# A change to a kernel

A Trainium2 kernel in Tile. Each change is traced through the code before it is run; then its result is given, and at the end why.

## The inputs

From the reference program:

~~~python
D_MODEL = 2048
BATCH = 1
SEQ = 256
DEPTH = 1
D_MIX = D_MODEL
A_HEADS = 4
A_HEAD_DIM = 128
A_VDIM = 2 * A_HEAD_DIM
A_WIDTH = A_HEADS * A_VDIM
Q_BLOCK = 128
M_HEADS = 4
M_QK_DIM = 128
M_VDIM = 256
M_WIDTH = M_HEADS * M_VDIM
M_CHUNK = 128
CONV_K = 4
GATE_CAP = 15.0
D_FF = 256 * ((8 * D_MODEL // 3 + 255) // 256)
EPS = 1e-6
SPLIT_SIZES = [
    A_HEADS * 2 * A_HEAD_DIM,
    A_HEADS * 2 * A_HEAD_DIM,
    A_WIDTH,
    M_HEADS * M_QK_DIM,
    M_HEADS * M_QK_DIM,
    M_WIDTH,
    M_WIDTH,
    M_HEADS,
    M_HEADS,
]
N_IN = sum(SPLIT_SIZES)
kernel_name = 'hymba_style_diffattn_mlstm_macaron'
_drawn_inputs = setup_inputs
def setup_inputs(seed: int = 0) -> dict:
    key = jax.random.key(seed)
    ks = jax.random.split(key, 24)
    f32 = jnp.float32
    def nrm(k, shape, scale):
        return jax.random.normal(k, shape, f32) * scale
    def gain(k, shape):
        return 1.0 + 0.02 * jax.random.normal(k, shape, f32)
    f_bias = jnp.linspace(3.0, 6.0, M_HEADS, dtype=f32)[None, :] + nrm(ks[13], (DEPTH, M_HEADS), 0.1)
    return {
        'x': nrm(ks[0], (BATCH, SEQ, D_MODEL), 1.0),
        'ffn1_norm': gain(ks[1], (DEPTH, D_MODEL)),
        'ffn1_w_gate': nrm(ks[2], (DEPTH, D_MODEL, D_FF), D_MODEL ** -0.5),
        'ffn1_w_up': nrm(ks[3], (DEPTH, D_MODEL, D_FF), D_MODEL ** -0.5),
        'ffn1_w_down': nrm(ks[4], (DEPTH, D_FF, D_MODEL), D_FF ** -0.5),
        'mix_norm': gain(ks[5], (DEPTH, D_MODEL)),
        'w_in': nrm(ks[6], (DEPTH, D_MODEL, N_IN), D_MODEL ** -0.5),
        'lam_q1': nrm(ks[7], (DEPTH, A_HEAD_DIM), 0.1),
        'lam_k1': nrm(ks[8], (DEPTH, A_HEAD_DIM), 0.1),
        'lam_q2': nrm(ks[9], (DEPTH, A_HEAD_DIM), 0.1),
        'lam_k2': nrm(ks[10], (DEPTH, A_HEAD_DIM), 0.1),
        'attn_head_norm': gain(ks[11], (DEPTH, A_HEADS, A_VDIM)),
        'conv_w': nrm(ks[12], (DEPTH, CONV_K, 1, 2 * M_HEADS * M_QK_DIM), CONV_K ** -0.5),
        'conv_b': nrm(ks[14], (DEPTH, 2 * M_HEADS * M_QK_DIM), 0.01),
        'b_igate': nrm(ks[15], (DEPTH, M_HEADS), 0.1),
        'b_fgate': f_bias,
        'mlstm_head_norm': gain(ks[16], (DEPTH, M_HEADS, M_VDIM)),
        'w_out': nrm(ks[17], (DEPTH, D_MIX, D_MODEL), D_MIX ** -0.5),
        'ffn2_norm': gain(ks[18], (DEPTH, D_MODEL)),
        'ffn2_w_gate': nrm(ks[19], (DEPTH, D_MODEL, D_FF), D_MODEL ** -0.5),
        'ffn2_w_up': nrm(ks[20], (DEPTH, D_MODEL, D_FF), D_MODEL ** -0.5),
        'ffn2_w_down': nrm(ks[21], (DEPTH, D_FF, D_MODEL), D_FF ** -0.5),
        'final_norm': gain(ks[22], (D_MODEL,)),
    }
def setup_inputs(seed=0):
    import zlib
    import numpy as np
    out = dict(_drawn_inputs(seed))
    spreads = {}
    factors = {'ffn1_norm': 5.133,
     'mix_norm': 2.869,
     'lam_k1': 3.802,
     'lam_q2': 3.709,
     'attn_head_norm': 142.518,
     'conv_b': 64.0,
     'b_igate': 200.0,
     'mlstm_head_norm': 188.994,
     'ffn2_norm': 28.343,
     'final_norm': 22.564}
    for name, (base, spread) in spreads.items():
        noise = np.random.default_rng([zlib.crc32(name.encode()), seed]).standard_normal(out[name].shape)
        drawn = base * np.exp(spread * noise) if base else spread * noise
        out[name] = __import__('jax').numpy.asarray(drawn.astype(out[name].dtype))
    for name, factor in factors.items():
        out[name] = (out[name] * factor).astype(out[name].dtype)
    return out
~~~

## The kernel

This version passes the check below. Parts that the changes do not touch are left out, as marked.

~~~python
import functools
import math
from contextlib import ExitStack
import concourse.bass as bass
import concourse.tile as tile
from concourse import mybir
from concourse._compat import with_exitstack
F32 = mybir.dt.float32
F32R = mybir.dt.float32r
BF16 = mybir.dt.bfloat16
AF = mybir.ActivationFunctionType
ALU = mybir.AluOpType
AX = mybir.AxisListType
PSUM = bass.MemoryType.PSUM
P = 128
D = 2048
S = 256
NT = S // P
KD = D // P
F = 5632
KF = F // P
CW = 512
NH = 4
DK = 128
VD = 256
EPS = 1e-6
CAP = 15.0
LAM_INIT = 0.8 - 0.6 * math.exp(0.0)
NEG = -1.0e30
UK = 2
NP = 4
PARTS = (4, 4, 3)
LK = 4
AHEAD = 400
XLATE = 75
WARM = 10
FLUSH = 3
G_FFN1, G_MIX, G_FFN2, G_CW, G_CB, G_ATT, G_ML = 0, 16, 32, 48, 80, 88, 96
N_PAR = 104
@with_exitstack
def tile_trunk_layer(ctx: ExitStack, tc: tile.TileContext, x, xt, par, bias_if, lamv, fnorm,
                     wg1, wu1, wd1, wqk0, wqk1, wqk2, win, wout, wg2, wu2, wd2, out):
    nc = tc.nc
    const = ctx.enter_context(tc.tile_pool(name="const", bufs=1))
    big = ctx.enter_context(tc.tile_pool(name="big", bufs=1))
    slots = ctx.enter_context(tc.tile_pool(name="slots", bufs=22))
    work = ctx.enter_context(tc.tile_pool(name="work", bufs=8))
    wr = ctx.enter_context(tc.tile_pool(name="wr", bufs=4))
    wrp = ctx.enter_context(tc.tile_pool(name="wrp", bufs=3))
    wsp = ctx.enter_context(tc.tile_pool(name="wsp", bufs=4))
    small = ctx.enter_context(tc.tile_pool(name="small", bufs=2))
    ps_acc = ctx.enter_context(tc.tile_pool(name="ps_acc", bufs=6, space=PSUM))
    ps_tr = ctx.enter_context(tc.tile_pool(name="ps_tr", bufs=2, space=PSUM))
    wqk = [wqk0, wqk1, wqk2]
    uid = [0]
    def nm(s):
        uid[0] += 1
        return f"{s}_{uid[0]}"
    prm = const.tile([P, N_PAR], F32, name="prm")
    nc.scalar.dma_start(prm, par)
    zeros = work.tile([P, CW], BF16, tag="w", name="zeros")
    nc.vector.memset(zeros, 0.0)
    touch = const.tile([1, 2], F32, name="touch")
    nc.vector.memset(touch, 0.0)
    nc.scalar.copy(touch[:, 0:1], touch[:, 1:2])
    warm = ps_tr.tile([P, CW], F32, tag="tr", name="warm")
    for _ in range(WARM):
        nc.tensor.matmul(warm, zeros[:, 0:P], zeros, start=True, stop=True)
    ident = const.tile([P, P], F32, name="ident")
    nc.gpsimd.memset(ident, 0.0)
    nc.gpsimd.affine_select(out=ident, in_=ident, compare_op=ALU.not_equal, fill=1.0, base=0,
                            pattern=[[-1, P]], channel_multiplier=1)
    ones = const.tile([P, P], F32, name="ones")
    nc.gpsimd.memset(ones, 1.0)
    upper = const.tile([P, P], F32, name="upper")
    nc.gpsimd.affine_select(out=upper, in_=ones, compare_op=ALU.is_ge, fill=0.0, base=0,
                            pattern=[[1, P]], channel_multiplier=-1)
    mhalf = const.tile([P, 8], F32, name="mhalf")
    nc.gpsimd.memset(mhalf, -0.5)
    ident_b = const.tile([P, P], BF16, name="ident_b")
    nc.vector.tensor_copy(ident_b, ident)
    mask_qk = const.tile([P, P], BF16, name="mask_qk")
# ... lines 83 to 85 left out
    mask_kq = const.tile([P, P], BF16, name="mask_kq")
# ... lines 87 to 89 left out
    nsel = const.tile([NH, NH, P], F32, name="nsel")
    nc.vector.tensor_scalar(nsel, ident[0:NH, 0:NH].unsqueeze(2).to_broadcast([NH, NH, P]),
                            -1.0, None, op0=ALU.mult)
    xres = big.tile([P, NT, D], F32, name="xres")
    def split_gain(src, gcol, hi, lo):
        nc.scalar.activation(hi, src, AF.Copy, scale=prm[:, gcol:gcol + 1])
        nc.vector.scalar_tensor_tensor(lo, src, prm[:, gcol:gcol + 1], hi.bitcast(F32),
                                       op0=ALU.mult, op1=ALU.subtract)
    def split(src, hi, lo):
        nc.scalar.copy(hi, src)
        nc.vector.tensor_tensor(out=lo, in0=src, in1=hi.bitcast(F32), op=ALU.subtract)
    def pair_tiles(pool, tag, shape):
        return (pool.tile(shape, F32R, tag=tag + "h", name=nm(tag + "h")),
                pool.tile(shape, F32R, tag=tag + "l", name=nm(tag + "l")))
    def load_w(src, pieces):
        raw = wr.tile([P, LK, src.shape[2]], F32, tag="raw", name=nm("raw"))
        with tc.high_priority(offset=AHEAD):
            o = 0
            for n in pieces:
                nc.sync.dma_start(raw[:, o:o + n, :], src[:, o:o + n, :])
                o += n
        return raw
    def split_w(raw, pieces):
        hi, lo = pair_tiles(wsp, "w", list(raw.shape))
        with tc.high_priority(offset=AHEAD):
            o = 0
            for n in pieces:
                split(raw[:, o:o + n, :], hi[:, o:o + n, :], lo[:, o:o + n, :])
                o += n
        return hi, lo
    def mm3(acc, lh, ll, rh, rl, first, last, on=False):
        nc.tensor.matmul(acc, lh, rh, start=first, stop=False, skip_group_check=on)
        nc.tensor.matmul(acc, lh, rl, start=False, stop=False, skip_group_check=on)
        nc.tensor.matmul(acc, ll, rh, start=False, stop=last, skip_group_check=on)
    def halves(xp, k, hb):
        if ("pair", k // 2) in xp:
            xh, xl = xp["pair", k // 2]
            i = 2 * (k % 2) + hb
            return xh[:, i, :], xl[:, i, :]
        xh, xl = xp[k // 4]
        sl = slice(hb * P, (hb + 1) * P)
        return xh[:, k % 4, sl], xl[:, k % 4, sl]
    pending = []
    def flush():
        for f in pending:
            f()
        pending.clear()
    def linear(xp, w, nk, last_units=1, ahead=None, in_pieces=False, w0=0):
        n = w.shape[3]
        accs = [ps_acc.tile([P, CW], F32, tag="acc", name=nm("acc"))[:, 0:n] for _ in range(NT)]
        def products(hb, u, rh, rl):
            for t in range(UK):
                k = u * UK + t
                mm3(accs[hb], *halves(xp, k, hb), rh[:, t, :], rl[:, t, :], k == 0, k == nk - 1)
        nu = nk // UK
        tail = []
        for u in range(nu):
            if u == FLUSH:
                flush()
            if ahead is not None and u % 2 == 0:
                ahead(u)
                ahead(u + 1)
            o = u * UK % LK
            if o == 0:
                raw = load_w(w[w0 + u * UK // LK],
                             (LK,) if not in_pieces else (UK, UK) if u else (1, 1, UK))
            rh, rl = split_w(raw[:, o:o + UK, :], (1, 1) if u == 0 and in_pieces else (UK,))
            products(0, u, rh, rl)
            if u < nu - last_units:
                products(1, u, rh, rl)
            else:
                tail.append((u, rh, rl))
        for t in tail:
            products(1, *t)
        return accs
    def rsq(ssum, n, div, name):
        v = small.tile([P, n], F32, tag="rsq_v", name=nm("rsqv"))
        nc.vector.tensor_scalar(v, ssum, 1.0 / div, EPS, op0=ALU.mult, op1=ALU.add)
        r = small.tile([P, n], F32, tag=name, name=nm(name))
        nc.gpsimd.tensor_tensor(out=r, in0=v, in1=mhalf[:, 0:n], op=ALU.pow)
        return r
    def square_sum(src, acc, scale=1.0):
        j = small.tile([P, CW], BF16, tag="junk", name=nm("junk"), bufs=1)
        nc.scalar.activation(j[:, 0:src.shape[-1]], src, AF.Square, scale=scale, accum_out=acc)
    def finish_norm(parts):
        tot = small.tile([P, NT], F32, tag="tot", name=nm("tot"))
        nc.vector.tensor_reduce(out=tot, in_=parts, axis=AX.X, op=ALU.add)
        return rsq(tot, NT, float(D), "rstd")
    def chunk_to_xt(c, gbase, xp, pairs=False):
        if not pairs:
            hi, lo = (slots.tile([P, 4, S], F32R, tag="s", name=nm("xt")) for _ in range(2))
            xp[c] = (hi, lo)
        for j in range(0, 4, 2):
            tr = ps_tr.tile([P, 2, S], F32, tag="tr", name=nm("tr"))
# ... lines 184 to 196 left out
    A1, B1, A2, B2, S1, S2, S3, S4 = range(8)
    def gained(src, gcol):
        g = slots.tile([P, 8, P], F32, tag="s", name=nm("xg"))
        for i in range(2):
            nc.scalar.activation(g[:, 2 * i:2 * i + 2, :].rearrange("p a b -> p (a b)"), src[:, i, :],
                                 AF.Copy, scale=prm[:, gcol + i:gcol + i + 1])
        return g
    def sum_tiles(xp, pair):
        xp["pair", pair] = tuple(slots.tile([P, 8, P], F32R, tag="s", name=nm("xs")) for _ in range(2))
        return xp["pair", pair]
    def sums(g):
        for o, a, b, op in ((S1, B1, B2, ALU.subtract), (S3, A1, B1, ALU.subtract),
                            (S2, S1, A1, ALU.subtract), (S4, A2, S2, ALU.add)):
            nc.vector.tensor_tensor(out=g[:, o, :], in0=g[:, a, :], in1=g[:, b, :], op=op)
    def residual(accs, c, scale, parts):
        for hb in range(NT):
            xs = xres[:, hb, c * CW:(c + 1) * CW]
            nc.vector.scalar_tensor_tensor(xs, accs[hb], scale, xs, op0=ALU.mult, op1=ALU.add)
            if parts is not None:
                square_sum(xs, parts[:, hb, c:c + 1])
    def hid_transposes(hs, hi, lo):
        for j in range(0, 4, 2):
            tr = ps_tr.tile([P, 2, S], F32, tag="tr", name=nm("tr"))
            for i in range(2):
                for hb in range(NT):
                    nc.tensor.transpose(tr[:, i, hb * P:(hb + 1) * P],
                                        hs[hb][:, (j + i) * P:(j + i + 1) * P], ident)
            split(tr, hi[:, j:j + 2, :], lo[:, j:j + 2, :])
    def wk(name):
        return work.tile([P, CW], F32, tag="w", name=nm(name))
    def gate(src, r):
        s = wk("sg")
        nc.scalar.activation(s, src, AF.Silu, scale=r)
        return s
    def gated(src, r, s):
        h = wk("hv")
        nc.vector.scalar_tensor_tensor(h, src, r, s, op0=ALU.mult, op1=ALU.mult)
        return h
    def soon(extra=40):
        return tc.high_priority(offset=AHEAD + extra)
    def paired(xp, wa, wb, nk, after_a):
        def bank():
            return ps_acc.tile([P, CW], F32, tag="acc", name=nm("acc"))
        def prod(acc, x, xi, w, wi, first, last, on=False):
            mm3(acc, x[0][:, xi, :], x[1][:, xi, :], w[0][:, wi, :], w[1][:, wi, :], first, last, on)
        def part(src, dst, i):
            split(src, dst[0][:, i, :], dst[1][:, i, :])
        def plain(w, k, accs, firsts, lasts, ons, hbs=(0, 1)):
            raw = wrp.tile([P, UK, CW], F32, tag="rawp", name=nm("rawp"))
            with tc.high_priority(offset=AHEAD):
                nc.sync.dma_start(raw, w[k // LK][:, k % LK:k % LK + UK, :])
            rh, rl = split_w(raw, (UK,))
            for hb in hbs:
                for t in range(UK):
                    mm3(accs[hb], *halves(xp, k + t, hb), rh[:, t, :], rl[:, t, :],
                        firsts[hb] and t == 0, lasts and t == UK - 1, ons[hb])
        raws = []
        n11, n21, p1, p7, p5, p6 = (bank() for _ in range(6))
        last = NP - 1
        late = None
        def late_p6(j, w, i):
            prod(p6, xp["pair", j], S2, w, i, j == 0, j == last)
        for j in range(NP):
            if j == 1:
                flush()
            x, k = xp["pair", j], 2 * j
            plain(wa, 2 * NP + k, (n11, n21), (j == 0,) * 2, False, (False,) * 2)
            raw = wr.tile([P, 4, CW], F32, tag="raw", name=nm("raw"))
            raws.append(raw)
            with tc.high_priority(offset=AHEAD):
                nc.sync.dma_start(raw[:, 0:2, :], wa[k // LK][:, k % LK:k % LK + 2, :])
                nc.sync.dma_start(raw[:, 2:4, :], wb[k // LK][:, k % LK:k % LK + 2, :])
                e = pair_tiles(wsp, "w", [P, 2, CW])
                part(raw[:, 0, :], e, 0)
                if late is not None:
                    part(late[:, 0, :], e, 1)
                    nc.gpsimd.dma_start(late[:, 0, :], late[:, 1, :], accum_op=ALU.add)
                nc.vector.tensor_tensor(out=raw[:, 0:4:2, :], in0=raw[:, 0:4:3, :],
                                        in1=raw[:, 2:3, :].to_broadcast([P, 2, CW]), op=ALU.add)
                f = pair_tiles(wsp, "w", [P, 2, CW])
                split(raw[:, 0:4:2, :], *f)
                nc.vector.tensor_tensor(out=raw[:, 0, :], in0=raw[:, 0, :], in1=raw[:, 3, :], op=ALU.add)
            prod(p1, x, A1, e, 0, j == 0, j == last)
            if late is not None:
                late_p6(j - 1, e, 1)
            prod(p7, x, S3, f, 1, j == 0, j == last)
            prod(p5, x, S1, f, 0, j == 0, j == last)
            late = raw
        with tc.high_priority(offset=AHEAD):
            e = pair_tiles(wsp, "w", [P, 2, CW])
            part(late[:, 0, :], e, 1)
            nc.gpsimd.dma_start(late[:, 0, :], late[:, 1, :], accum_op=ALU.add)
        late_p6(last, e, 1)
        u1, u2, u3, v = wk("u1"), wk("u2"), wk("u3"), wk("v")
        with soon():
            nc.scalar.copy(u1, p1)
            nc.vector.tensor_tensor(out=u2, in0=p6, in1=u1, op=ALU.add)
            nc.vector.tensor_tensor(out=u3, in0=p7, in1=u2, op=ALU.add)
            nc.vector.tensor_tensor(out=v, in0=p5, in1=u3, op=ALU.subtract)
        n12, n22 = p5, bank()
        def second(j):
            with tc.high_priority(offset=AHEAD):
                t = pair_tiles(wsp, "w", [P, 2, CW])
                split(raws[j][:, 0:2, :], *t)
            prod(n11, xp["pair", j], A2, t, 1, False, j == last)
            prod(n21, xp["pair", j], B2, t, 0, False, j == last)
        def third(j0):
            with tc.high_priority(offset=AHEAD):
                t = pair_tiles(wsp, "w", [P, 2, CW])
                for i in range(2):
                    part(raws[j0 + i][:, 3, :], t, i)
            for i in range(2):
                prod(n12, xp["pair", j0 + i], S4, t, i, False, False, True)
        def up(i, hbs=(0, 1)):
            plain(wb, 2 * NP + 2 * i, (n12, n22), (False, i == 0), i == NP - 1, (True, False), hbs)
        second(0)
        second(1)
        up(0)
        third(0)
        second(2)
        up(1)
        second(3)
        with soon():
            nc.vector.tensor_tensor(out=u1, in0=n11, in1=u1, op=ALU.add)
            nc.vector.tensor_tensor(out=u3, in0=n21, in1=u3, op=ALU.add)
            after_a([u1, u3])
        third(2)
        up(2)
        up(3)
        with soon():
            nc.vector.tensor_tensor(out=u2, in0=n12, in1=u2, op=ALU.subtract)
            nc.vector.tensor_tensor(out=v, in0=n22, in1=v, op=ALU.add)
        return [u2, v]
    def hidden(xp, rstd, wg, wu, chunks, first=None):
        hid = []
        for c in chunks:
            if c == 0 and first is not None:
                ag = linear(xp, wg[c], KD, ahead=first, in_pieces=True)
                r = rstd()
                sg = [gate(ag[hb], r[:, hb:hb + 1]) for hb in range(NT)]
                au = linear(xp, wu[c], KD)
            else:
                sg = []
                r = rstd()
                au = paired(xp, wg[c], wu[c], KD,
                            lambda ag: sg.extend(gate(ag[hb], r[:, hb:hb + 1]) for hb in range(NT)))
            with soon():
                hs = [gated(au[hb], r[:, hb:hb + 1], sg[hb]) for hb in range(NT)]
            hi = slots.tile([P, 4, S], F32R, tag="s", name=nm("hidh"))
            lo = slots.tile([P, 4, S], F32R, tag="s", name=nm("hidl"))
            pending.append(functools.partial(hid_transposes, hs, hi, lo))
            hid.append((hi, lo))
        return hid
    def ffn(xp, rstd, wg, wu, wd, finish, first=None):
        done = 0
        for part, n in enumerate(PARTS):
            hid = hidden(xp, rstd, wg, wu, range(done, done + n), first)
            for c in range(4):
                finish(c, functools.partial(linear, dict(enumerate(hid)), wd[c], n * 4, w0=done), part,
                       part == len(PARTS) - 1)
            done += n
    xp1 = {}
    gs = []
    def load_xt(u):
        k = u * UK
        c, o = k // 4, k % 4
        raw = slots.tile([P, UK, S], F32, tag="s", name=nm("xraw"))
        with tc.high_priority(offset=AHEAD):
            nc.sync.dma_start(raw, xt[:, k:k + UK, :])
            if u < NP:
                hi, lo = sum_tiles(xp1, u)
                for t in range(UK):
                    sl = slice(2 * t, 2 * t + 2)
                    split_gain(raw[:, t, :], G_FFN1 + k + t, hi[:, sl, :].rearrange("p a b -> p (a b)"),
                               lo[:, sl, :].rearrange("p a b -> p (a b)"))
                gs.append((raw, u, hi, lo))
            else:
                if o == 0:
                    xp1[c] = tuple(slots.tile([P, 4, S], F32R, tag="s", name=nm("xt")) for _ in range(2))
                hi, lo = xp1[c]
                for t in range(UK):
                    split_gain(raw[:, t, :], G_FFN1 + k + t, hi[:, o + t, :], lo[:, o + t, :])
        if u >= KD // UK - NP:
            raw, u0, hi, lo = gs.pop(0)
            g = gained(raw, G_FFN1 + u0 * UK)
            sums(g)
            split(g[:, 4:8, :], hi[:, 4:8, :], lo[:, 4:8, :])
        if u >= KD // UK - NT:
            hb = u - (KD // UK - NT)
            with tc.high_priority(offset=AHEAD - XLATE):
                nc.sync.dma_start(xres[:, hb, :], x[hb * P:(hb + 1) * P, :])
    parts1 = small.tile([P, NT, 4], F32, tag="parts", name="parts1")
    r1 = {}
    def rstd1():
        if not r1:
            for hb in range(NT):
                for c in range(4):
                    square_sum(xres[:, hb, c * CW:(c + 1) * CW], parts1[:, hb, c:c + 1])
            r1[0] = finish_norm(parts1)
        return r1[0]
    def mixt(shape, dt=F32, name="mx"):
        if math.prod(shape[1:]) <= 2 * (VD + 1):
            return work.tile(shape, dt, tag="w", name=nm(name))
        return slots.tile(shape, dt, tag="s", name=nm(name))
    parts2 = small.tile([P, NT, 4], F32, tag="parts", name="parts2")
    xp2 = {}
    def finish1(c, product, part, last):
        accs = product()
        residual(accs, c, 0.5, parts2 if last else None)
        if last:
            pending.append(functools.partial(chunk_to_xt, c, G_MIX, xp2))
    ffn(xp1, rstd1, wg1, wu1, wd1, finish1, first=load_xt)
    bif = const.tile([P, 8], F32, name="bif")
# ... lines 410 to 413 left out
    lsum = const.tile([P, 2], F32, name="lsum")
    nc.vector.tensor_reduce(out=lsum, in_=lv[:, 0:2, :], axis=AX.X, op=ALU.add)
    lexp = const.tile([P, 2], F32, name="lexp")
    nc.scalar.activation(lexp, lsum, AF.Exp)
    nlam = const.tile([P, 1], F32, name="nlam")
    nc.vector.tensor_tensor(out=nlam, in0=lexp[:, 1:2], in1=lexp[:, 0:1], op=ALU.subtract)
    nc.vector.tensor_scalar(nlam, nlam, -LAM_INIT, None, op0=ALU.add)
    gatt = const.tile([P, 8], F32, name="gatt")
    nc.vector.tensor_scalar(gatt, prm[:, G_ATT:G_ATT + 8], 1.0 - LAM_INIT, None, op0=ALU.mult)
    rm = {}
    def rstd2():
        if not rm:
            rm[0] = finish_norm(parts2)
        return rm[0]
    def evac(accs, dst):
        r = rstd2()
        for hb in range(NT):
            nc.scalar.activation(dst[hb], accs[hb], AF.Copy, scale=r[:, hb:hb + 1])
    def col_transposes(srcs, nct):
        t = mixt([P, nct, S], name="colT")
        def run():
            for j in range(0, nct, 2):
                tr = ps_tr.tile([P, 2, S], F32, tag="tr", name=nm("tr"))
                for i in range(2):
                    for hb in range(NT):
                        nc.tensor.transpose(tr[:, i, hb * P:(hb + 1) * P],
                                            srcs[hb][:, (j + i) * P:(j + i + 1) * P], ident)
                nc.scalar.copy(t[:, j:j + 2, :], tr)
        pending.append(run)
        return t
    def proj_T(c):
        accs = linear(xp2, win[c], KD)
        t = mixt([P, NT, CW], name="pj")
        evac(accs, [t[:, hb, :] for hb in range(NT)])
        return col_transposes([t[:, hb, :] for hb in range(NT)], 4)
    def conv_silu(src, i0):
        acc = mixt([P, NH, S], name="cv")
        for h in range(NH):
# ... lines 452 to 463 left out
    gp = const.tile([P, NT, 8], F32, name="gp")
    done = 0
    for c, w in enumerate(wqk):
        accs = linear(xp2, w, KD)
# ... lines 468 to 476 left out
        def run(t=t, nct=nct, done=done):
            for j in range(nct):
                i = done + j
                tr = ps_tr.tile([P, S], F32, tag="tr", name=nm("tr"))
                for hb in range(NT):
                    nc.tensor.transpose(tr[:, hb * P:(hb + 1) * P], t[:, hb, j * P:(j + 1) * P], ident)
                nc.scalar.copy(mT[i // NH][:, i % NH, :], tr)
# ... lines 484 to 488 left out
    def ct(shape, name):
        return const.tile(shape, F32, name=name)
# ... lines 491 to 515 left out
    mb = ps_acc.tile([P, CW], F32, tag="acc", name="mb")
# ... lines 517 to 529 left out
    mg = ps_acc.tile([P, CW], F32, tag="acc", name="mg")
    for hb in range(NT):
# ... lines 532 to 547 left out
    mm = ps_acc.tile([P, CW], F32, tag="acc", name="mmc")
    for hb in range(NT):
# ... lines 550 to 560 left out
        accs = linear(xp2, win[j], KD)
        for hb in range(NT):
# ... lines 563 to 568 left out
    for h in range(NH):
        rr = ps_acc.tile([P, CW], F32, tag="acc", name=nm("rr"))
# ... lines 571 to 578 left out
        st = ps_acc.tile([P, CW], F32, tag="acc", name=nm("st"))
# ... lines 580 to 583 left out
    def proj_tok(c0):
        ts = [mixt([P, 2, CW], name="pt") for _ in range(NT)]
        for j in range(2):
            accs = linear(xp2, win[c0 + j], KD)
            evac(accs, [ts[hb][:, j, :] for hb in range(NT)])
        return [t.rearrange("p a b -> p (a b)") for t in ts]
    den8 = ct([P, NT, NH], "den8")
    hms = [mixt([P, NH, VD], name="hm") for _ in range(NT)]
    for h in range(NH):
        for hb in range(NT):
            ps = ps_acc.tile([P, CW], F32, tag="acc", name=nm("num"))
# ... lines 595 to 609 left out
    for hb in range(NT):
# ... lines 611 to 623 left out
    for h in range(NH):
        q, k, o = qT[h // 2], kT[h // 2], 2 * (h % 2)
        mx = small.tile([P, 4], F32, tag="amx", name=nm("amx"))
        sm = small.tile([P, 4], F32, tag="asm", name=nm("asm"))
        e = mixt([P, 2, 3 * P], name="aexp")
        for hb in range(NT):
            n = (hb + 1) * P
            ps = ps_acc.tile([P, 2, S], F32, tag="acc", name=nm("sc"))
# ... lines 632 to 644 left out
        for hb in range(NT):
            n = (hb + 1) * P
            nl = small.tile([P, 1], F32, tag="nl", name=nm("nl"))
# ... lines 648 to 652 left out
        tr = ps_tr.tile([P, CW], F32, tag="tr", name=nm("tr"))
# ... lines 654 to 658 left out
    yT = []
    def y_tiles():
        yT.append((mixt([P, 4, S], F32R, "yh"), mixt([P, 4, S], F32R, "yl")))
        return yT[-1]
    def y_transposes(halves, kt, gain):
        hi, lo = yT[kt // 4]
        tr = ps_tr.tile([P, 2, S], F32, tag="tr", name=nm("tr"))
# ... lines 666 to 676 left out
    for h in range(NH):
        if h % 2 == 0:
            y_tiles()
        ps = ps_acc.tile([P, NT, VD], F32, tag="acc", name=nm("av"))
# ... lines 681 to 684 left out
        ss = small.tile([P, NT], F32, tag="ssa", name=nm("ssa"))
        for hb in range(NT):
# ... lines 687 to 689 left out
        for hb in range(NT):
            nc.vector.tensor_scalar(y[:, hb, :], ps[:, hb, :], ra[:, hb:hb + 1], None, op0=ALU.mult)
        pending.append(functools.partial(y_transposes, [y[:, hb, :] for hb in range(NT)], 2 * h, gatt))
    r = rstd2()
    for j in range(2):
        accs = linear(xp2, win[8 + j], KD)
        y_tiles()
        sg = mixt([P, NT, CW], name="og")
        for hb in range(NT):
            nc.scalar.activation(sg[:, hb, :], accs[hb], AF.Sigmoid, scale=r[:, hb:hb + 1])
        for i in range(2):
            h = 2 * j + i
            y = mixt([P, NT, VD], name="yb")
            for hb in range(NT):
                n = hb * NH + h
                nc.vector.scalar_tensor_tensor(y[:, hb, :], hms[hb][:, h, :], fm[:, n:n + 1],
                                               sg[:, hb, i * VD:(i + 1) * VD],
                                               op0=ALU.mult, op1=ALU.mult)
            pending.append(functools.partial(y_transposes, [y[:, hb, :] for hb in range(NT)], 8 + 2 * h,
                                             prm[:, G_ML:G_ML + 8]))
    parts3 = small.tile([P, NT, 4], F32, tag="parts", name="parts3")
    xp3 = {}
    for c in range(4):
        accs = linear(yT, wout[c], KD)
        residual(accs, c, 1.0, parts3)
        pending.append(functools.partial(chunk_to_xt, c, G_FFN2, xp3, c < NP // 2))
    r3 = {}
    def rstd3():
        if not r3:
            r3[0] = finish_norm(parts3)
        return r3[0]
    fn = []
    parts4 = [small.tile([P, 4], F32, tag=f"parts4{hb}", name=f"parts4{hb}") for hb in range(NT)]
    def store(hb):
        tot = small.tile([P, 1], F32, tag="tot4", name=nm("tot"))
        nc.vector.tensor_reduce(out=tot, in_=parts4[hb], axis=AX.X, op=ALU.add)
        r = rsq(tot, 1, float(D), "rstd4")
        for c in (1, 0, 3, 2):
            xs = xres[:, hb, c * CW:(c + 1) * CW]
            if c == 0 or c == 2:
                nc.scalar.activation(xs, xs, AF.Copy, scale=r)
            elif c == 1:
                nc.vector.tensor_scalar(xs, xs, r, None, op0=ALU.mult)
            else:
                nc.vector.scalar_tensor_tensor(xs, xs, r, fn[1][:, 1, :], op0=ALU.mult, op1=ALU.mult)
            (nc.sync if c % 2 else nc.scalar).dma_start(out[hb * P:(hb + 1) * P, c * CW:(c + 1) * CW], xs)
    def finish2(c, product, part, last):
        if not last:
            residual(product(), c, 0.5, None)
            return
        if not fn:
            fn.extend(slots.tile([P, 2, CW], F32, tag="s", name=nm("fn")) for _ in range(2))
            for i in range(2):
                nc.scalar.dma_start(fn[i], fnorm[i * 1024:(i + 1) * 1024].partition_broadcast(P))
        accs = product(last_units=3 if c == 3 else 1)
        for hb in range(NT):
            xs = xres[:, hb, c * CW:(c + 1) * CW]
            nc.vector.scalar_tensor_tensor(xs, accs[hb], 0.5, xs, op0=ALU.mult, op1=ALU.add)
            square_sum(xs, parts4[hb][:, c:c + 1])
            if c < 3:
                nc.vector.tensor_tensor(out=xs, in0=xs, in1=fn[c // 2][:, c % 2, :], op=ALU.mult)
            else:
                store(hb)
    ffn(xp3, rstd3, wg2, wu2, wd2, finish2)
def kernel(**inputs):
    import numpy as np
    import concourse.bacc as bacc
    from concourse.bass_utils import run_bass_kernel_spmd
    a = {k: np.asarray(v) for k, v in inputs.items()}
    def chunks(w, cw=CW):
        k, n = w.shape
        return np.ascontiguousarray(
            w.reshape(k // (LK * P), LK, P, n // cw, cw).transpose(3, 0, 2, 1, 4))
    x = np.ascontiguousarray(a["x"][0])
    win = a["w_in"][0]
    rows = [a["ffn1_norm"][0].reshape(16, P), a["mix_norm"][0].reshape(16, P),
            a["ffn2_norm"][0].reshape(16, P), a["conv_w"][0].reshape(32, P),
            a["conv_b"][0].reshape(8, P), a["attn_head_norm"][0].reshape(8, P),
            a["mlstm_head_norm"][0].reshape(8, P)]
    arrays = {
        "x": x,
        "xt": np.ascontiguousarray(x.reshape(S, KD, P).transpose(2, 1, 0)),
        "par": np.ascontiguousarray(np.concatenate(rows, axis=0).T),
        "bias_if": np.concatenate([a["b_igate"][0], a["b_fgate"][0]]),
        "lamv": np.concatenate([a["lam_q1"][0], a["lam_q2"][0], a["lam_k1"][0], a["lam_k2"][0]]),
        "fnorm": np.ascontiguousarray(a["final_norm"]),
        "wg1": chunks(a["ffn1_w_gate"][0]),
        "wu1": chunks(a["ffn1_w_up"][0]),
        "wd1": chunks(a["ffn1_w_down"][0]),
        "wqk0": chunks(np.concatenate([win[:, 6144:], win[:, 3072:3456]], axis=1), 392)[0],
        "wqk1": chunks(win[:, 3456:3840], 384)[0],
        "wqk2": chunks(win[:, 3840:4096], 256)[0],
        "win": chunks(np.concatenate([win[:, 4096:5120], win[:, 0:3072], win[:, 5120:6144]], axis=1)),
        "wout": chunks(a["w_out"][0]),
        "wg2": chunks(a["ffn2_w_gate"][0]),
        "wu2": chunks(a["ffn2_w_up"][0]),
        "wd2": chunks(a["ffn2_w_down"][0]),
    }
    nc = bacc.Bacc("TRN2", target_bir_lowering=False, num_devices=1)
    feed, args = {}, []
    for name, v in arrays.items():
        feed[f"in_{name}_dram"] = v
        args.append(nc.dram_tensor(f"in_{name}_dram", v.shape, mybir.dt.from_np(v.dtype),
                                   kind="ExternalInput").ap())
    args.append(nc.dram_tensor("out_0_dram", (S, D), F32, kind="ExternalOutput").ap())
    with tile.TileContext(nc) as tc:
        tile_trunk_layer(tc, *args)
    r = run_bass_kernel_spmd(nc, [feed], core_ids=[0])
    return r.results[0]["out_0_dram"].reshape(1, S, D)
~~~

## The check

Each version is built for the chip and then run in the instruction-level simulator with its race detector on. The run must end, and the outputs must be finite and agree with the reference within bounds. A version can fail by a data race, a semaphore race, a deadlock, NaN or inf, wrong values, a read of memory that it has not written, or a refusal by the build. The simulator fills memory that was never written with NaN and refuses most reads of bytes that still belong to an earlier tile. Tile gives a tile its slot at its first write; tiles of one tag take their slots in the order in which the code first writes them, while other ready work may be reordered; a deadlock over slots is found when the kernel is built.

## Change 1, to the kernel above

~~~diff
--- before.py
+++ after.py
@@ -34,6 +34,7 @@
 AHEAD = 400
 XLATE = 75
 WARM = 10
+LAST_UNITS = 3
 FLUSH = 3
 G_FFN1, G_MIX, G_FFN2, G_CW, G_CB, G_ATT, G_ML = 0, 16, 32, 48, 80, 88, 96
 N_PAR = 104
@@ -134,9 +135,9 @@
         for f in pending:
             f()
         pending.clear()
-    def linear(xp, w, nk, last_units=1, ahead=None, in_pieces=False, w0=0):
+    def units(accs, xp, w, nk, last_units=1, ahead=None, in_pieces=False, w0=0):
         n = w.shape[3]
-        accs = [ps_acc.tile([P, CW], F32, tag="acc", name=nm("acc"))[:, 0:n] for _ in range(NT)]
+        accs += [ps_acc.tile([P, CW], F32, tag="acc", name=nm("acc"))[:, 0:n] for _ in range(NT)]
         def products(hb, u, rh, rl):
             for t in range(UK):
                 k = u * UK + t
@@ -159,8 +160,15 @@
                 products(1, u, rh, rl)
             else:
                 tail.append((u, rh, rl))
+            if u < nu - 1:
+                yield
         for t in tail:
             products(1, *t)
+        yield
+    def linear(xp, w, nk, **kw):
+        accs = []
+        for _ in units(accs, xp, w, nk, **kw):
+            pass
         return accs
     def rsq(ssum, n, div, name):
         v = small.tile([P, n], F32, tag="rsq_v", name=nm("rsqv"))
@@ -234,126 +242,140 @@
         return h
     def soon(extra=40):
         return tc.high_priority(offset=AHEAD + extra)
-    def paired(xp, wa, wb, nk, after_a):
-        def bank():
-            return ps_acc.tile([P, CW], F32, tag="acc", name=nm("acc"))
-        def prod(acc, x, xi, w, wi, first, last, on=False):
-            mm3(acc, x[0][:, xi, :], x[1][:, xi, :], w[0][:, wi, :], w[1][:, wi, :], first, last, on)
-        def part(src, dst, i):
-            split(src, dst[0][:, i, :], dst[1][:, i, :])
-        def plain(w, k, accs, firsts, lasts, ons, hbs=(0, 1)):
+    def bank():
+        return ps_acc.tile([P, CW], F32, tag="acc", name=nm("acc"))
+    class Paired:
+        def __init__(self, xp, wa, wb, nk):
+            self.xp, self.wa, self.wb, self.nk = xp, wa, wb, nk
+            self.raws = []
+        def prod(self, acc, j, xi, w, wi, first, last, on=False):
+            xh, xl = self.xp["pair", j]
+            mm3(acc, xh[:, xi, :], xl[:, xi, :], w[0][:, wi, :], w[1][:, wi, :], first, last, on)
+        def first(self):
+            self.p1, self.p6, self.p7, self.p5 = (bank() for _ in range(4))
+            for j in range(NP):
+                k = 2 * j
+                raw = wr.tile([P, 4, CW], F32, tag="raw", name=nm("raw"))
+                self.raws.append(raw)
+                at, end = j == 0, j == NP - 1
+                with tc.high_priority(offset=AHEAD):
+                    nc.sync.dma_start(raw[:, 0:2, :], self.wa[k // LK][:, k % LK:k % LK + 2, :])
+                    nc.sync.dma_start(raw[:, 2:4, :], self.wb[k // LK][:, k % LK:k % LK + 2, :])
+                    f = pair_tiles(wsp, "w", [P, 2, CW])
+                    sums = f[1].bitcast(F32)
+                    nc.vector.tensor_tensor(out=sums, in0=raw[:, 0:4:3, :],
+                                            in1=raw[:, 2:3, :].to_broadcast([P, 2, CW]), op=ALU.add)
+                    nc.scalar.copy(raw[:, 2, :], sums[:, 0, :])
+                    nc.gpsimd.dma_start(raw[:, 2, :], raw[:, 3, :], accum_op=ALU.add)
+                    e = pair_tiles(wsp, "w", [P, 2, CW])
+                    split(sums, *f)
+                    split(raw[:, 0:3:2, :], *e)
+                self.prod(self.p5, j, S1, f, 0, at, end)
+                self.prod(self.p7, j, S3, f, 1, at, end)
+                self.prod(self.p1, j, A1, e, 0, at, end)
+                self.prod(self.p6, j, S2, e, 1, at, end)
+                with tc.high_priority(offset=AHEAD):
+                    nc.gpsimd.dma_start(raw[:, 2, :], raw[:, 1, :], accum_op=ALU.add)
+                yield
+        def combine(self):
+            u1, u2, u3 = wk("u1"), wk("u2"), wk("u3")
+            p1, p5, p6, p7 = self.p1, self.p5, self.p6, self.p7
+            with soon():
+                nc.scalar.copy(u1, p1)
+                nc.vector.tensor_tensor(out=u2, in0=p6, in1=u1, op=ALU.add)
+                nc.vector.tensor_tensor(out=p7, in0=p7, in1=u2, op=ALU.add)
+                nc.scalar.copy(u3, p7)
+                nc.vector.tensor_tensor(out=p6, in0=p5, in1=u3, op=ALU.subtract)
+                nc.vector.tensor_tensor(out=p5, in0=p5, in1=u2, op=ALU.subtract)
+        def plain(self, w, i, accs):
+            k = 2 * NP + UK * i
             raw = wrp.tile([P, UK, CW], F32, tag="rawp", name=nm("rawp"))
             with tc.high_priority(offset=AHEAD):
                 nc.sync.dma_start(raw, w[k // LK][:, k % LK:k % LK + UK, :])
             rh, rl = split_w(raw, (UK,))
-            for hb in hbs:
+            for hb in range(NT):
                 for t in range(UK):
-                    mm3(accs[hb], *halves(xp, k + t, hb), rh[:, t, :], rl[:, t, :],
-                        firsts[hb] and t == 0, lasts and t == UK - 1, ons[hb])
-        raws = []
-        n11, n21, p1, p7, p5, p6 = (bank() for _ in range(6))
-        last = NP - 1
-        late = None
-        def late_p6(j, w, i):
-            prod(p6, xp["pair", j], S2, w, i, j == 0, j == last)
-        for j in range(NP):
-            if j == 1:
-                flush()
-            x, k = xp["pair", j], 2 * j
-            plain(wa, 2 * NP + k, (n11, n21), (j == 0,) * 2, False, (False,) * 2)
-            raw = wr.tile([P, 4, CW], F32, tag="raw", name=nm("raw"))
-            raws.append(raw)
-            with tc.high_priority(offset=AHEAD):
-                nc.sync.dma_start(raw[:, 0:2, :], wa[k // LK][:, k % LK:k % LK + 2, :])
-                nc.sync.dma_start(raw[:, 2:4, :], wb[k // LK][:, k % LK:k % LK + 2, :])
-                e = pair_tiles(wsp, "w", [P, 2, CW])
-                part(raw[:, 0, :], e, 0)
-                if late is not None:
-                    part(late[:, 0, :], e, 1)
-                    nc.gpsimd.dma_start(late[:, 0, :], late[:, 1, :], accum_op=ALU.add)
-                nc.vector.tensor_tensor(out=raw[:, 0:4:2, :], in0=raw[:, 0:4:3, :],
-                                        in1=raw[:, 2:3, :].to_broadcast([P, 2, CW]), op=ALU.add)
-                f = pair_tiles(wsp, "w", [P, 2, CW])
-                split(raw[:, 0:4:2, :], *f)
-                nc.vector.tensor_tensor(out=raw[:, 0, :], in0=raw[:, 0, :], in1=raw[:, 3, :], op=ALU.add)
-            prod(p1, x, A1, e, 0, j == 0, j == last)
-            if late is not None:
-                late_p6(j - 1, e, 1)
-            prod(p7, x, S3, f, 1, j == 0, j == last)
-            prod(p5, x, S1, f, 0, j == 0, j == last)
-            late = raw
-        with tc.high_priority(offset=AHEAD):
-            e = pair_tiles(wsp, "w", [P, 2, CW])
-            part(late[:, 0, :], e, 1)
-            nc.gpsimd.dma_start(late[:, 0, :], late[:, 1, :], accum_op=ALU.add)
-        late_p6(last, e, 1)
-        u1, u2, u3, v = wk("u1"), wk("u2"), wk("u3"), wk("v")
-        with soon():
-            nc.scalar.copy(u1, p1)
-            nc.vector.tensor_tensor(out=u2, in0=p6, in1=u1, op=ALU.add)
-            nc.vector.tensor_tensor(out=u3, in0=p7, in1=u2, op=ALU.add)
-            nc.vector.tensor_tensor(out=v, in0=p5, in1=u3, op=ALU.subtract)
-        n12, n22 = p5, bank()
-        def second(j):
-            with tc.high_priority(offset=AHEAD):
-                t = pair_tiles(wsp, "w", [P, 2, CW])
-                split(raws[j][:, 0:2, :], *t)
-            prod(n11, xp["pair", j], A2, t, 1, False, j == last)
-            prod(n21, xp["pair", j], B2, t, 0, False, j == last)
-        def third(j0):
-            with tc.high_priority(offset=AHEAD):
-                t = pair_tiles(wsp, "w", [P, 2, CW])
+                    mm3(accs[hb], *halves(self.xp, k + t, hb), rh[:, t, :], rl[:, t, :],
+                        False, k + t == self.nk - 1, True)
+        def second(self):
+            n11, n21, n12 = self.p1, self.p7, self.p5
+            def bare(j):
+                with tc.high_priority(offset=AHEAD):
+                    t = pair_tiles(wsp, "w", [P, 2, CW])
+                    split(self.raws[j][:, 1:3, :], *t)
+                self.prod(n11, j, A2, t, 0, False, False, True)
+                self.prod(n21, j, B2, t, 1, False, False, True)
+            def upper(j0):
+                with tc.high_priority(offset=AHEAD):
+                    t = pair_tiles(wsp, "w", [P, 2, CW])
+                    for i in range(2):
+                        split(self.raws[j0 + i][:, 3, :], t[0][:, i, :], t[1][:, i, :])
                 for i in range(2):
-                    part(raws[j0 + i][:, 3, :], t, i)
-            for i in range(2):
-                prod(n12, xp["pair", j0 + i], S4, t, i, False, False, True)
-        def up(i, hbs=(0, 1)):
-            plain(wb, 2 * NP + 2 * i, (n12, n22), (False, i == 0), i == NP - 1, (True, False), hbs)
-        second(0)
-        second(1)
-        up(0)
-        third(0)
-        second(2)
-        up(1)
-        second(3)
-        with soon():
-            nc.vector.tensor_tensor(out=u1, in0=n11, in1=u1, op=ALU.add)
-            nc.vector.tensor_tensor(out=u3, in0=n21, in1=u3, op=ALU.add)
-            after_a([u1, u3])
-        third(2)
-        up(2)
-        up(3)
-        with soon():
-            nc.vector.tensor_tensor(out=u2, in0=n12, in1=u2, op=ALU.subtract)
-            nc.vector.tensor_tensor(out=v, in0=n22, in1=v, op=ALU.add)
-        return [u2, v]
-    def hidden(xp, rstd, wg, wu, chunks, first=None):
+                    self.prod(n12, j0 + i, S4, t, i, False, False, True)
+            bare(0)
+            self.plain(self.wa, 0, (n11, n21))
+            flush()
+            bare(1)
+            upper(0)
+            self.plain(self.wa, 1, (n11, n21))
+            bare(2)
+            self.plain(self.wa, 2, (n11, n21))
+            bare(3)
+            upper(2)
+            self.plain(self.wa, 3, (n11, n21))
+            return [n11, n21]
+        def third(self):
+            for i in range(NP):
+                self.plain(self.wb, i, (self.p5, self.p6))
+                yield
+    def weave(main, other, n):
+        for _ in main:
+            for _ in range(n):
+                next(other, None)
+        for _ in other:
+            pass
+    def hidden(xp, rstd, wg, wu, chunks, other, first=None):
         hid = []
+        def inner(ag, au):
+            r = rstd()
+            sg = [gate(ag[hb], r[:, hb:hb + 1]) for hb in range(NT)]
+            hi = slots.tile([P, 4, S], F32R, tag="s", name=nm("hidh"))
+            lo = slots.tile([P, 4, S], F32R, tag="s", name=nm("hidl"))
+            hid.append((hi, lo))
+            def end():
+                with soon():
+                    hs = [gated(au[hb], r[:, hb:hb + 1], sg[hb]) for hb in range(NT)]
+                pending.append(functools.partial(hid_transposes, hs, hi, lo))
+            return end
         for c in chunks:
             if c == 0 and first is not None:
-                ag = linear(xp, wg[c], KD, ahead=first, in_pieces=True)
-                r = rstd()
-                sg = [gate(ag[hb], r[:, hb:hb + 1]) for hb in range(NT)]
-                au = linear(xp, wu[c], KD)
-            else:
-                sg = []
-                r = rstd()
-                au = paired(xp, wg[c], wu[c], KD,
-                            lambda ag: sg.extend(gate(ag[hb], r[:, hb:hb + 1]) for hb in range(NT)))
-            with soon():
-                hs = [gated(au[hb], r[:, hb:hb + 1], sg[hb]) for hb in range(NT)]
-            hi = slots.tile([P, 4, S], F32R, tag="s", name=nm("hidh"))
-            lo = slots.tile([P, 4, S], F32R, tag="s", name=nm("hidl"))
-            pending.append(functools.partial(hid_transposes, hs, hi, lo))
-            hid.append((hi, lo))
+                ag, au = linear(xp, wg[c], KD, ahead=first, in_pieces=True), []
+                other = (units(au, xp, wu[c], KD), inner(ag, au), 2)
+                continue
+            p = Paired(xp, wg[c], wu[c], KD)
+            stream, end, n = other
+            weave(p.first(), stream, n)
+            p.combine()
+            end()
+            other = (p.third(), inner(p.second(), (p.p5, p.p6)), 1)
+        for _ in other[0]:
+            pass
+        other[1]()
         return hid
-    def ffn(xp, rstd, wg, wu, wd, finish, first=None):
+    def ffn(xp, rstd, wg, wu, wd, finish, other, first=None):
         done = 0
         for part, n in enumerate(PARTS):
-            hid = hidden(xp, rstd, wg, wu, range(done, done + n), first)
+            hid = hidden(xp, rstd, wg, wu, range(done, done + n), other, first)
+            last = part == len(PARTS) - 1
             for c in range(4):
-                finish(c, functools.partial(linear, dict(enumerate(hid)), wd[c], n * 4, w0=done), part,
-                       part == len(PARTS) - 1)
+                accs = []
+                stream = units(accs, dict(enumerate(hid)), wd[c], n * 4, w0=done,
+                               last_units=LAST_UNITS if c == 3 and last else 1)
+                other = (stream, functools.partial(finish, c, accs, last), n // 2)
+                if last or c < 3:
+                    for _ in stream:
+                        pass
+                    other[1]()
             done += n
     xp1 = {}
     gs = []
@@ -400,12 +422,11 @@
         return slots.tile(shape, dt, tag="s", name=nm(name))
     parts2 = small.tile([P, NT, 4], F32, tag="parts", name="parts2")
     xp2 = {}
-    def finish1(c, product, part, last):
-        accs = product()
+    def finish1(c, accs, last):
         residual(accs, c, 0.5, parts2 if last else None)
         if last:
             pending.append(functools.partial(chunk_to_xt, c, G_MIX, xp2))
-    ffn(xp1, rstd1, wg1, wu1, wd1, finish1, first=load_xt)
+    ffn(xp1, rstd1, wg1, wu1, wd1, finish1, None, first=load_xt)
     bif = const.tile([P, 8], F32, name="bif")
     nc.scalar.dma_start(bif, bias_if.partition_broadcast(P))
     lv = mixt([P, 4, P], name="lv")
@@ -709,10 +730,16 @@
                                              prm[:, G_ML:G_ML + 8]))
     parts3 = small.tile([P, NT, 4], F32, tag="parts", name="parts3")
     xp3 = {}
-    for c in range(4):
-        accs = linear(yT, wout[c], KD)
+    def finish_out(c, accs):
         residual(accs, c, 1.0, parts3)
         pending.append(functools.partial(chunk_to_xt, c, G_FFN2, xp3, c < NP // 2))
+    for c in range(4):
+        accs = []
+        stream = units(accs, yT, wout[c], KD)
+        if c < 3:
+            for _ in stream:
+                pass
+            finish_out(c, accs)
     r3 = {}
     def rstd3():
         if not r3:
@@ -733,15 +760,14 @@
             else:
                 nc.vector.scalar_tensor_tensor(xs, xs, r, fn[1][:, 1, :], op0=ALU.mult, op1=ALU.mult)
             (nc.sync if c % 2 else nc.scalar).dma_start(out[hb * P:(hb + 1) * P, c * CW:(c + 1) * CW], xs)
-    def finish2(c, product, part, last):
+    def finish2(c, accs, last):
         if not last:
-            residual(product(), c, 0.5, None)
+            residual(accs, c, 0.5, None)
             return
         if not fn:
             fn.extend(slots.tile([P, 2, CW], F32, tag="s", name=nm("fn")) for _ in range(2))
             for i in range(2):
                 nc.scalar.dma_start(fn[i], fnorm[i * 1024:(i + 1) * 1024].partition_broadcast(P))
-        accs = product(last_units=3 if c == 3 else 1)
         for hb in range(NT):
             xs = xres[:, hb, c * CW:(c + 1) * CW]
             nc.vector.scalar_tensor_tensor(xs, accs[hb], 0.5, xs, op0=ALU.mult, op1=ALU.add)
@@ -750,7 +776,7 @@
                 nc.vector.tensor_tensor(out=xs, in0=xs, in1=fn[c // 2][:, c % 2, :], op=ALU.mult)
             else:
                 store(hb)
-    ffn(xp3, rstd3, wg2, wu2, wd2, finish2)
+    ffn(xp3, rstd3, wg2, wu2, wd2, finish2, (stream, functools.partial(finish_out, 3, accs), 2), None)
 def kernel(**inputs):
     import numpy as np
     import concourse.bacc as bacc
~~~

### Trace

1. The hunks in order.
 - `LAST_UNITS = 3` is a constant.
 - `linear` becomes the generator `units` plus a wrapper. It touches PSUM tag "acc" and SBUF tags "raw", "wh", "wl".
 - `paired` becomes class `Paired` (`first`, `combine`, `second`, `third`). It uses four "acc" banks, "raw", "rawp", "wh"/"wl" and three "w" work tiles.
 - `weave` interleaves a `first()` with another stream. `hidden` and `ffn` pass `other = (stream, end, n)` on.
 - `finish1` and `finish2` take `accs`. `finish_out` defers the fourth `wout` chunk into the second ffn.
 - The pools are unchanged: `wr` bufs=4, `wrp` 3, `wsp` 4, `ps_acc` 6.

2. Weight algebra of `first`. Call the four rows of `raw` r0, r1 (from `wa`) and r2, r3 (from `wb`). `sums` receives r0+r2 and r3+r2. `nc.scalar.copy(raw[:, 2, :], sums[:, 0, :])` gives raw2 = r0+r2, and the first accumulating DMA gives r0+r2+r3. `split(raw[:, 0:3:2, :], *e)` yields e0 = r0 and e1 = r0+r2+r3, used with A1 for p1 and S2 for p6. The last DMA adds r1. `bare` splits rows 1 and 2, so t0 = r1 goes with A2 and t1 = r0+r1+r2+r3 with B2. The old code paired the same sums with the same factors. The values agree.

3. Does the in-place `split(sums, *f)` spoil its input? `hi` is copied from `sums` first. Then `lo` is written as `sums - hi` over the same bytes, each element at its own address, with unit-aligned identical patterns. The copy of `sums[:, 0, :]` into raw2 is an earlier reader in the trace, so the rewrite of `lo` waits for it. The final writer of `f[1]` is the F32R subtraction, though its first writer goes through `bitcast(F32)`; the Trainium skill does not say whether a builder minds that first write. No arithmetic fault is visible.

4. PSUM in `combine` and `second`. After `first`, p1, p5, p6 and p7 have their written-bits set by their own groups. `combine` rewrites p7 = p7+u2, p6 = p5-u3, then p5 = p5-u2; p6 is formed before p5 changes. Each of these instructions has one PSUM input and one SBUF input. The Trainium skill's page "PSUM — Partial Sum Buffer" states that VectorE writes neither set nor clear the bits, and that a matmul without `first_mm` accumulates where the bit is set. Therefore `bare`, `plain` and `upper` with start False add onto these seeds. n11 = p1+…, n21 = u3+…, p5 = p5-u2+…, p6 = p5-u3+… match the old u1, u3, u2, v. `k + t == self.nk - 1` is true at i=3, t=1 (8+6+1 = 15). This closes.

5. Banks during a weave. `first` holds four and the stream's `accs` two, which makes six, equal to `ps_acc`. In the first ffn, `ag` is read by the gates emitted inside `inner(ag, au)`, before `p.first()` runs, so its banks can be freed. In later chunks p5 and p6 of the old pair are the stream's two, while p1 and p7 are freed by the gates. Six suffice here.

6. SBUF tag "raw" during a weave, which was not shared this way before. `first` appends each tile to `self.raws`. Its last readers are `split(self.raws[j][:, 1:3, :], *t)` in `bare` and `split(self.raws[j0 + i][:, 3, :], …)` in `upper`, both in `second()`. So four tiles P0..P3 live until then, and `wr` has four slots. Does the woven stream also take "raw" tiles?

7. `other` for chunk 1 of the first ffn is `(units(au, xp, wu[c], KD), …, 2)`. Its `nu` is 16/2 = 8, and `if o == 0: raw = load_w(…)` fires at u = 0, 2, 4, 6. Call these S0..S3; they use `wr` with tag "raw". `weave` runs one `first` trip and then two units:
 - trip 0: P0, then u0, u1: S0;
 - trip 1: P1, then u2, u3: S1;
 - trip 2: P2, then u4, u5: S2;
 - trip 3: P3, then u6, u7: S3.

8. Slots by hand. P0, S0, P1, S1 fill the four. P2 takes S0's slot once units 0 and 1 have split it. S2 takes S1's after units 2 and 3. P3 takes S2's after units 4 and 5. Now P0, P1, P2, P3 hold all four, and S3 has its first write, the DMA in `load_w`, still to come. It needs one of P0..P3 to be released.

9. Could P0 be released early, by `bare(0)` and `upper(0)` being scheduled ahead of S3? Their splits write fresh `pair_tiles(wsp, "w", …)`, tags "wh" and "wl". In code order the pairs made by `split_w` for units 6 and 7 precede those of `bare(0)`. Tiles of one tag are first written in code order, so `bare(0)`'s pair cannot take its slot before unit 6's pair is written. Unit 6's pair is split from S3. High priority changes which ready work goes first, not this order.

10. The cycle is therefore: S3's load waits for the release of P0 (or P1..P3); that release waits for `bare(0)` and `upper(0)`; their output tiles wait behind unit 6's pair; unit 6's pair waits for S3. Is there another release? The final accumulating DMA and the `e` split do not end P0's life, since `second` still reads rows 1, 2 and 3. P1..P3 have later readers still. Nothing breaks the cycle.

11. Is step 7 sensitive to the loop's bounds? `first` yields four times and `n` is 2, so exactly eight `next` calls run inside `weave`; unit 6 is reached in trip 3, after P3's loads have been traced. The old code had no such mix: `paired` ran alone and its unpaired rows used `wrp`. `third()` uses "rawp", so chunks fed by `third` are unaffected. The woven `wd` streams with n=4 (nk=16, 2 units per trip) and the woven fourth `wout` stream repeat the same pattern as step 7.

12. Remaining places. `au` is an empty list when `inner` captures it, and is filled by the generator before `end()` indexes it. `end` for `wd` chunk 3 runs after the stream drains. For the second ffn, pairs 0..3 come from `wout` chunks 0 and 1, flushed by unit 3 of chunks 1 and 2; chunk 2 is flushed at unit 3 of the woven stream, and chunk 3 in the `flush()` after `plain(self.wa, 0, …)`, before k = 12 is used. `rstd3` is first called after `finish_out(3)`. Parts of `chunk_to_xt` are left out, so its inner lines are not judged.

13. Weighing. The algebra, written-bits, bank count and name order close. The four `wr` slots do not: nine lines of evidence reduce to four long-lived P tiles plus S3 queued behind P3, with the `wsp` order blocking the escape. It holds on every schedule that keeps code order within a tag, and is met at the first weave, while the kernel is being built. The forecast is a slot deadlock; the only softer doubt is the F32 first write to an F32R tile in step 3.

Verdict before the run: it deadlocks (chance of passing: 8 in 100).

### Result

The version deadlocked.

~~~text
DeadlockException: Deadlock detected!
Tile rawp_136_797 (needed by I-798, InstDMACopy from kernel.py::294) is waiting for a slot of tag 'rawp' of pool 'wrp' (bufs=3); all of that tag's slots are held by rawp_115_675, rawp_124_729, rawp_129_757.
Tile raw_103_618 (needed by I-619, InstDMACopy from kernel.py::110) is waiting for a slot of tag 'raw' of pool 'wr' (bufs=4); all of that tag's slots are held by raw_66_406, raw_78_469, raw_88_530, raw_98_591.
If the tiles on a line above must be live at the same time, raise bufs= for their tag or give some of them another tag.
  line 821, in kernel: with tile.TileContext(nc) as tc:
~~~

## Trying a fix

Steps 7 to 10 found this fault. In the first line of the message `raw_103_618` is S3 and its holders `raw_66_406`, `raw_78_469`, `raw_88_530`, `raw_98_591` are P0 to P3; the `rawp_136_797` line follows from it. Woven streams need staging outside `wr`.

~~~diff
--- before.py
+++ after.py
@@ -136,5 +136,5 @@
             f()
         pending.clear()
-    def units(accs, xp, w, nk, last_units=1, ahead=None, in_pieces=False, w0=0):
+    def units(accs, xp, w, nk, last_units=1, ahead=None, in_pieces=False, w0=0, woven=False):
         n = w.shape[3]
         accs += [ps_acc.tile([P, CW], F32, tag="acc", name=nm("acc"))[:, 0:n] for _ in range(NT)]
@@ -152,8 +152,14 @@
                 ahead(u + 1)
             o = u * UK % LK
-            if o == 0:
-                raw = load_w(w[w0 + u * UK // LK],
-                             (LK,) if not in_pieces else (UK, UK) if u else (1, 1, UK))
-            rh, rl = split_w(raw[:, o:o + UK, :], (1, 1) if u == 0 and in_pieces else (UK,))
+            if woven:
+                rows = wrp.tile([P, UK, n], F32, tag="rawp", name=nm("rawp"))
+                with tc.high_priority(offset=AHEAD):
+                    nc.sync.dma_start(rows, w[w0 + u * UK // LK][:, o:o + UK, :])
+            else:
+                if o == 0:
+                    raw = load_w(w[w0 + u * UK // LK],
+                                 (LK,) if not in_pieces else (UK, UK) if u else (1, 1, UK))
+                rows = raw[:, o:o + UK, :]
+            rh, rl = split_w(rows, (1, 1) if u == 0 and in_pieces else (UK,))
             products(0, u, rh, rl)
             if u < nu - last_units:
@@ -351,5 +357,5 @@
             if c == 0 and first is not None:
                 ag, au = linear(xp, wg[c], KD, ahead=first, in_pieces=True), []
-                other = (units(au, xp, wu[c], KD), inner(ag, au), 2)
+                other = (units(au, xp, wu[c], KD, woven=True), inner(ag, au), 2)
                 continue
             p = Paired(xp, wg[c], wu[c], KD)
@@ -371,5 +377,6 @@
                 accs = []
                 stream = units(accs, dict(enumerate(hid)), wd[c], n * 4, w0=done,
-                               last_units=LAST_UNITS if c == 3 and last else 1)
+                               last_units=LAST_UNITS if c == 3 and last else 1,
+                               woven=c == 3 and not last)
                 other = (stream, functools.partial(finish, c, accs, last), n // 2)
                 if last or c < 3:
@@ -736,5 +743,5 @@
     for c in range(4):
         accs = []
-        stream = units(accs, yT, wout[c], KD)
+        stream = units(accs, yT, wout[c], KD, woven=c == 3)
         if c < 3:
             for _ in stream:
~~~

All woven streams now stage two rows in `rawp`, and each tile is released by its own split, so P0 to P3 alone hold `raw` until `second`. No pool grows, and six banks cover four products plus two accumulators. Later weaves, which the deadlock hid, may still show a slot or value fault, as may the F32 write into an F32R tile. These are modest doubts beside a closed slot cycle. Chance of passing: 82 in 100.

The patched version was refused by the build.

~~~text
DOES NOT COMPILE: [INTERNAL_ERROR] [NCC_INLA001] Unhandled exception with message: === BIR verification failed ===
Reason: Instruction output is consumed by FP32r matmult I-421 but is not rounded to FP32r
Instruction: I-411
Opcode: TensorTensor
Instruction Source: (TensorTensor: I-411)Source Kernel "kernel:"File "kernel.py",line 272
Output index: 0
Argument AP:
Access Pattern: [[1024,128],[1,1024]]
Offset: 0
Memory Location: {wl_68_410}@SB<0,211008>(128x4096)#Internal DebugInfo: <wl_68_410||[128, 2, 512]>
[cut]
~~~

### A second try, on top of the first

The slot deadlock is gone; a second fault that it hid, the doubt of step 3, now shows. The message names TensorTensor I-411 at line 272 and `wl_68_410`, pattern `[[1024,128],[1,1024]]`: both rows of `f[1]`. The change's line `sums = f[1].bitcast(F32)` lets the addition write unrounded F32 into an F32R tile that matmult I-421 consumes. The later subtraction in `split(sums, *f)` rounds, but the build refuses the earlier writer too. The rest of the message is cut. A repair must hold the sums in F32 memory that no matmul reads. Rounding them on write would lose the part that `lo` carries, and a new tile costs space. Row 0 of `raw` is free once its split fills `e` index 0. Both sums can then lie in rows 0 and 2, as in `paired`; row 0 later gathers r3 and r1, and `bare` reads rows 0 and 1. No other printed F32R tile is written through a bitcast.

~~~diff
--- before.py
+++ after.py
@@ -268,13 +268,12 @@
                     nc.sync.dma_start(raw[:, 0:2, :], self.wa[k // LK][:, k % LK:k % LK + 2, :])
                     nc.sync.dma_start(raw[:, 2:4, :], self.wb[k // LK][:, k % LK:k % LK + 2, :])
+                    e = pair_tiles(wsp, "w", [P, 2, CW])
+                    split(raw[:, 0, :], e[0][:, 0, :], e[1][:, 0, :])
+                    nc.vector.tensor_tensor(out=raw[:, 0:4:2, :], in0=raw[:, 0:4:3, :],
+                                            in1=raw[:, 2:3, :].to_broadcast([P, 2, CW]), op=ALU.add)
                     f = pair_tiles(wsp, "w", [P, 2, CW])
-                    sums = f[1].bitcast(F32)
-                    nc.vector.tensor_tensor(out=sums, in0=raw[:, 0:4:3, :],
-                                            in1=raw[:, 2:3, :].to_broadcast([P, 2, CW]), op=ALU.add)
-                    nc.scalar.copy(raw[:, 2, :], sums[:, 0, :])
-                    nc.gpsimd.dma_start(raw[:, 2, :], raw[:, 3, :], accum_op=ALU.add)
-                    e = pair_tiles(wsp, "w", [P, 2, CW])
-                    split(sums, *f)
-                    split(raw[:, 0:3:2, :], *e)
+                    split(raw[:, 0:4:2, :], *f)
+                    nc.gpsimd.dma_start(raw[:, 0, :], raw[:, 3, :], accum_op=ALU.add)
+                    split(raw[:, 0, :], e[0][:, 1, :], e[1][:, 1, :])
                 self.prod(self.p5, j, S1, f, 0, at, end)
                 self.prod(self.p7, j, S3, f, 1, at, end)
@@ -282,5 +281,5 @@
                 self.prod(self.p6, j, S2, e, 1, at, end)
                 with tc.high_priority(offset=AHEAD):
-                    nc.gpsimd.dma_start(raw[:, 2, :], raw[:, 1, :], accum_op=ALU.add)
+                    nc.gpsimd.dma_start(raw[:, 0, :], raw[:, 1, :], accum_op=ALU.add)
                 yield
         def combine(self):
@@ -309,7 +308,7 @@
                 with tc.high_priority(offset=AHEAD):
                     t = pair_tiles(wsp, "w", [P, 2, CW])
-                    split(self.raws[j][:, 1:3, :], *t)
-                self.prod(n11, j, A2, t, 0, False, False, True)
-                self.prod(n21, j, B2, t, 1, False, False, True)
+                    split(self.raws[j][:, 0:2, :], *t)
+                self.prod(n11, j, A2, t, 1, False, False, True)
+                self.prod(n21, j, B2, t, 0, False, False, True)
             def upper(j0):
                 with tc.high_priority(offset=AHEAD):
~~~

Every writer of an F32R weight tile is now a rounding split, and the in-place addition is the one that `paired` passed with. Row 0 ends as r0+r1+r2+r3 and row 1 stays r1, so indices 1 and 0 feed A2 and B2 correctly. Rows 1 and 3 remain intact, and no pool grows. The `e` pair is held a little longer within four slots. Numeric or race faults in later weaves remain untested; they are a modest risk. Chance of passing: 87 in 100.

The patched version passed the check.

The patched version builds and passes in the simulator, so the slot cycle and the unrounded write are gone; it was not run on a chip. The first try misplaced one thing: `raw_103_618` stands in the second of the message's two "Tile" lines, and the first is the one for `rawp_136_797`. Woven streams give up four-row loads, and the first accumulating DMA now waits for the reads that split `f`. No run tested `woven` on each stream alone. "Woven streams need staging outside `wr`" is too strong: the message also offers a higher `bufs=`, which was not tried.

## Why change 1 failed

Two rules decide. The check states that tiles of one tag are first written in code order, so a release cannot come when the read that would give it writes a tile queued behind one that itself needs the waiting tile. Here the splits in `bare(0)` and `upper(0)` write "wh"/"wl" pairs behind unit 6's pair, which is split from S3. Before the change `paired` ran alone. The second rule is the build's refusal, as the message puts it: an arithmetic output such as this TensorTensor's, consumed by an FP32r matmult, must be rounded to FP32r, even where a later instruction overwrites it. Before the change the sums lay in `raw`, which is F32.

On a chip. The build stops while the instructions are being ordered, so no program exists and nothing reaches a chip.

The trace in hindsight. Steps 6 to 10 decided the first fault and hold. Step 11's claim that the woven `wd` and `wout` streams repeat the pattern was not tested alone, since the build stopped at the first weave; the patched version moves both to "rawp". The trace did not follow the "rawp" queue, which is a consequence. The doubt in step 3 over the F32 first write was a real fault, hidden until the deadlock was gone; step 13 weighed it as a softer doubt. Its finding on the arithmetic was never put to a run, because the patch took those lines away. Step 12 left the hidden part of `chunk_to_xt` unjudged; the patched version passes with it as it stands.

To carry over. When two streams that used to run one after the other are interleaved, list which tiles of each shared tag stay live past the interleaving and count them against `bufs`. Then check whether the reads that would release them write tiles queued, in code order, behind the stream that is waiting. When a matmul operand tile is borrowed as scratch, check every writer of it for rounding, and not just the last one.
